# A change to a kernel

A Trainium2 kernel in raw Bass. Each change is traced through the code before it is run; then its result is given, and at the end why.

## The inputs

From the reference program:

~~~python
D_MODEL = 1024
BATCH = 1
SEQ = 512
DEPTH = 2
DEC_BATCH = 8
DEC_SEQ = 4
PAST_LEN = 2048
PAGE_SIZE = 128
HEAD_DIM = 64
N_Q_HEADS = 12
N_KV_HEADS = 4
GQA_GROUP = N_Q_HEADS // N_KV_HEADS
WINDOW = 128
Q_BLOCK = WINDOW
ROPE_THETA = 10000.0
CONV_CH = N_Q_HEADS * HEAD_DIM
CONV_W = 3
N_MEM = 256
N_X_HEADS = 4
X_DIM = N_X_HEADS * HEAD_DIM
D_FF = 4 * D_MODEL
N_MIXERS = 2
N_ATT_LAYERS = (DEPTH + 1) // 2
N_CONV_LAYERS = DEPTH // 2
ATT_IN = N_Q_HEADS * HEAD_DIM + 2 * N_KV_HEADS * HEAD_DIM + X_DIM
CONV_IN = 3 * CONV_CH + X_DIM
MIX_OUT = CONV_CH + X_DIM
EPS = 1e-6
NEG = -1e30
kernel_name = "hybrid_swa_sink_shortconv_memxattn_step"
_drawn_inputs = setup_inputs
def setup_inputs(seed: int = 0) -> dict:
    key = jax.random.key(seed)
    ks = jax.random.split(key, 24)
    f32 = jnp.float32
    def nrm(k, shape, scale=1.0):
        return jax.random.normal(k, shape, f32) * scale
    def gain(k, shape):
        return 1.0 + 0.05 * jax.random.normal(k, shape, f32)
    return {
        "x_prompt": nrm(ks[0], (BATCH, SEQ, D_MODEL)),
        "x_sample": nrm(ks[1], (DEC_BATCH, DEC_SEQ, D_MODEL)),
        "mem_prompt": nrm(ks[2], (BATCH, N_MEM, D_MODEL)),
        "cache_swa_k": nrm(ks[3], (N_ATT_LAYERS, DEC_BATCH, WINDOW, N_KV_HEADS, HEAD_DIM)),
        "cache_swa_v": nrm(ks[4], (N_ATT_LAYERS, DEC_BATCH, WINDOW, N_KV_HEADS, HEAD_DIM)),
        "state_conv": nrm(ks[5], (N_CONV_LAYERS, DEC_BATCH, CONV_W - 1, CONV_CH)),
        "cache_mem_k": nrm(ks[6], (DEPTH, DEC_BATCH, N_MEM, N_X_HEADS, HEAD_DIM)),
        "cache_mem_v": nrm(ks[7], (DEPTH, DEC_BATCH, N_MEM, N_X_HEADS, HEAD_DIM)),
        "norm_mix": gain(ks[8], (DEPTH, D_MODEL)),
        "w_in_att": nrm(ks[9], (N_ATT_LAYERS, D_MODEL, ATT_IN), D_MODEL ** -0.5),
        "q_norm_att": gain(ks[10], (N_ATT_LAYERS, HEAD_DIM)),
        "k_norm_att": gain(ks[11], (N_ATT_LAYERS, HEAD_DIM)),
        "sinks": nrm(ks[12], (N_ATT_LAYERS, N_Q_HEADS), 0.5),
        "w_in_conv": nrm(ks[13], (N_CONV_LAYERS, D_MODEL, CONV_IN), D_MODEL ** -0.5),
        "conv_w": nrm(ks[14], (N_CONV_LAYERS, CONV_W, CONV_CH), CONV_W ** -0.5),
        "norm_mem": gain(ks[15], (DEPTH, D_MODEL)),
        "w_mem_kv": nrm(ks[16], (DEPTH, D_MODEL, 2 * X_DIM), D_MODEL ** -0.5),
        "q_norm_x": gain(ks[17], (DEPTH, HEAD_DIM)),
        "k_norm_x": gain(ks[18], (DEPTH, HEAD_DIM)),
        "w_out": nrm(ks[19], (DEPTH, MIX_OUT, D_MODEL), MIX_OUT ** -0.5),
        "norm_mlp": gain(ks[20], (DEPTH, D_MODEL)),
        "w_up": nrm(ks[21], (DEPTH, D_MODEL, D_FF), D_MODEL ** -0.5),
        "w_down": nrm(ks[22], (DEPTH, D_FF, D_MODEL), D_FF ** -0.5),
    }
def setup_inputs(seed=0):
    import zlib
    import numpy as np
    out = dict(_drawn_inputs(seed))
    spreads = {}
    factors = {'q_norm_att': 5.609, 'sinks': 8.0, 'q_norm_x': 8.0}
    for name, (base, spread) in spreads.items():
        noise = np.random.default_rng([zlib.crc32(name.encode()), seed]).standard_normal(out[name].shape)
        drawn = base * np.exp(spread * noise) if base else spread * noise
        out[name] = __import__('jax').numpy.asarray(drawn.astype(out[name].dtype))
    for name, factor in factors.items():
        out[name] = (out[name] * factor).astype(out[name].dtype)
    return out
~~~

## The kernel

This version passes the check below. Parts that the changes do not touch are left out, as marked.

~~~python
from contextlib import ExitStack
import numpy as np
import concourse.bass as bass
from concourse import mybir
D = 1024
SEQ = 512
SB, ST = 8, 4
NS = SB * ST
NT = SEQ + NS
HALF = NT // 2
KC = D // 128
NMEM = 256
HD = 64
NQH, NKV, NXH = 12, 4, 4
GRP = NQH // NKV
# ... lines 16 to 18 left out
WROW = 2 * GRP * ST
# ... lines 20 to 22 left out
SCALE = HD ** -0.5
# ... lines 24 to 40 left out
C_MASKS = C_MASKP + 256
C_BLK = C_MASKS + 132
# ... lines 43 to 46 left out
def build_kernel(nc, xT, memT, wst, cst, rope, swakT, swav, xkT, xv, yT, o_kp, o_vp, o_cp, o_mk, o_mv,
# ... lines 48 to 58 left out
    X, _ = place("x_res", [128, KC, NT])
# ... lines 60 to 70 left out
    at_s = at_v + 2 * (SEQ + 8) * 4
# ... lines 72 to 87 left out
    pts, _ = place("pts", [128, 2, 4 * 4 * WROW], at=at_tmp + 2 * SB * (128 + WROW) * 4)
# ... lines 89 to 91 left out
    memv, _ = place("memv", [128, 2, 2, NXH * HD])
    vp, at_vp = place("vp", [128, 4, NKV * HD])
    vn, _ = place("vn", [128, NKV * HD])
# ... lines 95 to 97 left out
    vb, at_vb = place("vb", [128, SB, NKV * HD])
# ... lines 99 to 102 left out
    sm = [sm01[:, 0], sm01[:, 1], sm2[:, :, :]]
# ... lines 104 to 107 left out
    with ExitStack() as ctx:
        def sem(name):
            return ctx.enter_context(nc.semaphore(name))
        zps = [ctx.enter_context(nc.psum_tensor(f"zps{i}", [128, 2, 512], f32)) for i in range(2)]
        tps = ctx.enter_context(nc.psum_tensor("tps", [128, 2, 512], f32))
        ops = ctx.enter_context(nc.psum_tensor("ops", [128, 2, 512], f32))
# ... lines 114 to 118 left out
        ld = {n: sem("ld_" + n) for n in ("con", "con2", "mem0", "mem1", "x", "rope", "kt", "vb", "kx0", "kx1", "vx0", "vx1")}
# ... lines 120 to 129 left out
        g_s, g_max, g_sink, g_exp, g_p, g_t, g_pt, g_o, g_ohi, g_olo = (
# ... lines 131 to 148 left out
        def zp(slot, n=HALF):
            return zps[slot][:, :, 0:n]
# ... lines 151 to 157 left out
        NORMS = [("mem", l, c) for l in range(2) for c in range(2)]
# ... lines 159 to 164 left out
        def norm_src(n):
            kind, l, i = NORMS[n]
            return tmp[:, 4, i * 256:(i + 1) * 256] if kind == "mem" else Zs[l][:, i, :]
        def norm_gain(n):
            kind, l, i = NORMS[n]
            return 4 + l if kind == "mem" else (2 + l if kind == "qx" else (1 if i < 2 else 0))
        def norm_panel(n):
# ... lines 172 to 178 stand in the diff
        G_L1 = len(GR)
        GR += [("sx", 1, 0)] + [("xp", 1, h) for h in range(NXH)]
        def units(j):
            return {"swa": GRP, "xp": 4, "ss": 4, "sx": 1}[GR[j][0]]
        def width(j):
            kind, a, b = GR[j]
            return (128 if a == 0 else 256) if kind == "swa" else (132 if kind == "ss" else 256)
        def first_sink(j):
            kind, a, b = GR[j]
            return {"swa": 3 * b, "ss": NQH}.get(kind)
        def score_banks(j):
            return zps[j % 2] if j < G_L1 else tps
        J_SS = GR.index(("ss", 0, 0))
# ... lines 192 to 219 stand in the diff
                parts.append((lambda A, of: A[:, hp * 3:hp * 3 + 3, a * 128:(a + 1) * 128],
                              ops[:, hp, 0:384].rearrange("p (g t) -> p g t", g=3)))
# ... lines 222 to 228 stand in the diff
                    rows = ops[r:r + 64, c, 0:SB * WROW].rearrange("p (b f g t) -> p f g b t", b=SB, f=2, t=ST)
                    parts.append((lambda A, of, r=r, c=c: A[r:r + 64, c * GRP:(c + 1) * GRP, SEQ:NT].rearrange(
                        "p g (b t) -> p g b t", b=SB), rows[:, h % 2]))
                else:
                    rows = ops[r:r + 64, c, XCOL:512].rearrange("p (b k t) -> p b k t", b=SB, t=ST)
                    parts.append((lambda A, of, r=r, to=6 + c: samples(A, of, r, to), rows[:, :, h, :]))
            return parts
        O0_READY = [max(n for n in range(P_L0) if k in product_chunks(n)) + 1 for k in range(KC)]
        O1_ORDER = [0, 1, 2, 3, 4, 6, 7, 5]
        def at_s(j):
            return 4 + 3 * (j - G_L1)
        L1 = range(G_L1, len(GR))
        block = ctx.enter_context(nc.Block())
        @block.sync
        def _(sp):
            for i in range(2):
                sp.dma_start(memx[:, 4 * i:4 * i + 4, :], memT[:, 4 * i:4 * i + 4, :]).then_inc(ld[f"mem{i}"], 16)
# ... lines 246 to 254 left out
        def _(pe):
            tfree, ofree = [None], [None]
            def take(cell):
                if cell[0] is not None:
                    pe.wait_ge(*cell[0])
            def panel(q, p, hi, lo, c0=0, c1=NT, ready=None, guard=True, order=range(KC), between=None):
# ... lines 261 to 267 left out
                for j, k in enumerate(order):
# ... lines 269 to 275 left out
                    if j == KC - 1:
                        mm.then_inc(z_full[slot], 1)
                    if between is not None:
                        between(j)
            def colsum(n, cols):
# ... lines 281 to 284 left out
                for h in range(parts):
                    mm = pe.matmul(tps[:, h, 0:w], ones, pacc[:, h * w:(h + 1) * w], start=True, stop=True)
                mm.then_inc(s_full, 1)
                tfree[0] = (s_sd, n)
            def headsum(n):
# ... lines 290 to 293 left out
                for h in range(parts):
                    mm = pe.matmul(tps[:, h, 0:w], headones, tmp[:, n % 2, h * w:(h + 1) * w], start=True, stop=True)
                mm.then_inc(n_ms, 1)
                tfree[0] = (n_sd, n + 1)
            def swapped(r):
                pe.wait_ge(n_out, N_ATT + r + 1)
                take(ofree)
                for h in range(2):
                    mm = pe.matmul(ops[:, h, 0:HALF], swap, z0[:, r, h * HALF:(h + 1) * HALF], start=True, stop=True)
                mm.then_inc(r_sw, 1)
                ofree[0] = (r_out, r + 1)
            def turn_memv(n):
                l, c = n // 2, n % 2
                taken(pe, Q_MEM + l, 2 + c)
                take(ofree)
                for t in range(2):
                    mm = pe.transpose(ops[:, t, 0:128], tmp[:, 5, c * 256 + t * 128:c * 256 + (t + 1) * 128], ident)
                mm.then_inc(v_t, 1)
                ofree[0] = (v_out, n + 1)
            def turn_v(c):
                taken(pe, Q_ATT + 2, 2 + c)
                take(ofree)
                for t in range(4):
                    pe.transpose(ops[:, 0, t * 128:(t + 1) * 128], z0[:, 10 + c, t * 128:(t + 1) * 128], ident)
                pe.transpose(ops[0:NS, 1, 0:128], z0[:, 10 + c, SEQ:NT], ident).then_inc(v_t, 1)
                ofree[0] = (v_out, 5 + c)
            def scores(j):
                kind, a, b = GR[j]
                s = score_banks(j)
                if j < 2:
                    for p in (2, 3):
                        taken(pe, Q_OUT0 - 1, p)
                if j < G_L1 and j >= 2:
                    pe.wait_ge(g_max, j - 1)
                if j >= G_L1:
                    take(tfree)
                if j < 4:
                    pe.wait_ge(kz_rdy, 2)
                    pe.wait_ge(r_out, 5 if b < 2 else 8)
                for u in range(units(j)):
                    out = s[:, u // 2, (u % 2) * 256:(u % 2) * 256 + width(j)]
                    if kind == "swa":
                        mm = pe.matmul(out, z0[:, 2 + (b // 2) * 3 + u, a * 128:(a + 1) * 128],
                                       kz[:, b, max(a - 1, 0) * 128:(a + 1) * 128], start=True, stop=True)
                    elif kind == "xp":
                        pe.wait_ge(n_out, N_QX[a] + 2)
                        mm = pe.matmul(out, Zs[a][:, (8 if a == 0 else 0) + b // 2, u * 128:(u + 1) * 128],
                                       memkz[:, a, b, :], start=True, stop=True)
                    elif kind == "ss":
                        pe.wait_ge(kt_new, 2)
                        pe.wait_ge(qp_rdy, 1)
                        for bb in range(4):
                            at = u * 4 * (128 + WROW) + bb * 128
                            mm = pe.matmul(out, qwin.rearrange("p k r -> p (k r)")[:, at:at + 128],
                                           kt[:, u // 2, u % 2 * 4 + bb, :], start=(bb == 0), stop=(bb == 3))
                    else:
                        pe.wait_ge(qp_rdy, 2 + a)
                        for hb in range(2):
                            pe.wait_ge(ld[f"kx{hb}"], 16 * (a + 1))
                            for hp in range(2):
                                for bb in range(4):
                                    c = (hb * 4 + bb) * 128
                                    mm = pe.matmul(out, (qpad0, qpad1)[a][:, hp, c:c + 128], kxs[hb][:, hp, bb, :],
                                                   start=(hb == 0 and hp == 0 and bb == 0),
                                                   stop=(hb == 1 and hp == 1 and bb == 3))
                mm.then_inc(g_s, 1)
            def turn_p(j):
                pe.wait_ge(g_p, j + 1)
                take(tfree)
                for u in range(units(j)):
                    for t in range(width(j) // 128):
                        mm = pe.transpose(tps[:, t, u * 128:(u + 1) * 128], sm[j % 3][:, u, t * 128:(t + 1) * 128], ident)
                    if GR[j][0] == "ss":
                        mm = pe.transpose(tps[0:NS, 1, u * 128:(u + 1) * 128], sm[j % 3][:, u, 160:192], ident)
                mm.then_inc(g_t, 1)
# ... lines 369 to 414 stand in the diff
                    for hp in hps:
                        for t in range(2):
                            mm = pe.matmul(ops[:, hp, XCOL + s_ * 16:XCOL + s_ * 16 + 16],
                                           vxs[s_ // 4][:, t, s_ % 4, hp * 128:(hp + 1) * 128],
                                           probs[:, t, s_ * 16:s_ * 16 + 16], start=(t == 0), stop=(t == 1))
                return mm
            def attention_0():
                for j in range(G_L1 + 3):
                    if j < G_L1:
                        scores(j)
                    if j == 0:
                        turn_v(1)
                    if 0 <= j - 2 < G_L1:
# ... lines 428 to 433 stand in the diff
                        panel(q0, 0, *act_hl[l], ready=ready, order=order)
                    else:
                        panel(q0 + m // 4, m % 4, *act_hl[l])
            def mlp_group(q, l, u0, first=None, stat=None):
                for m in range(8):
                    panel(q + m // 4, m % 4, *act_hl[1 - l], ready=first if m == 0 else None)
# ... lines 440 to 443 left out
            def mlp(q0, l, first, stat):
                mlp_group(q0, l, 32 * l, first, stat)
# ... lines 446 to 449 left out
            pe.wait_ge(ld["con2"], 16)
# ... lines 451 to 461 left out
            for i in range(12):
                panel(Q_ATT + i // 4, i % 4, *act_hl[0], ready=normed(0) if i == 0 else None)
                if i == 0:
                    turn_memv(3)
                    colsum(2, NT)
                if 1 <= i <= 10:
                    headsum(N_ATT + i - 1)
                if 2 <= i <= 9:
                    swapped(i - 2)
                if i == 11:
                    turn_v(0)
            attention_0()
            out_proj(Q_OUT0, 0, lambda k: (g_olo, O0_READY[k]), range(KC))
            mlp(Q_MLP0, 0, normed(1), 3)
            def between_sx(k):
                mm = values_sx(1, (k,), (0, 1))
                if k == SB - 1:
                    mm.then_inc(g_o, 1)
            for i in range(20):
                panel(Q_CONV + i // 4, i % 4, *act_hl[1], ready=normed(2) if i == 0 else None,
                      between=between_sx if i == at_s(J_SX[1]) + 4 else None)
# ... lines 483 to 486 left out
                for j in L1:
                    if i == at_s(j) + 2:
                        turn_p(j)
                    if i == at_s(j) + 3 and j != J_SX[1]:
                        values(j)
                for j in L1:
                    if i == at_s(j):
                        scores(j)
# ... lines 495 to 497 left out
        def _(dve):
            chained = [0]
            def link(ins):
                chained[0] += 1
                ins.then_inc(ch, 1)
# ... lines 503 to 509 left out
            def take_scaled(q, p, out, cols=NT):
                full(dve, q, p)
                if cols > 512:
                    ins = dve.tensor_tensor(halves(out), zp(p % 2), halves(rstd[:, :]), ALU.mult)
                else:
                    ins = dve.tensor_tensor(out, zps[p % 2][:, 0, 0:cols], rstd[:, 0:cols], ALU.mult)
                ins.then_inc(z_free[p % 2], 1)
# ... lines 517 to 520 left out
            def head_norm(n):
# ... lines 522 to 527 left out
                if kind == "mem":
                    dve.wait_ge(mkz_zero, 1)
                    for hf in range(2):
                        r = slice(64 * hf, 64 * hf + 64)
                        ins = dve.scalar_tensor_tensor(out=memkz[r, l, 2 * i + hf, :], in0=src[r],
                                                       scalar=hgain(norm_gain(n), r.start, r.stop),
                                                       in1=tmp[r, 3, 0:cols], op0=ALU.mult, op1=ALU.mult)
                else:
                    ins = dve.scalar_tensor_tensor(out=src, in0=src, scalar=hgain(norm_gain(n)), in1=tmp[:, 3, :],
                                                   op0=ALU.mult, op1=ALU.mult)
                ins.then_inc(n_out, 1)
            def rotary_sin(r):
# ... lines 540 to 542 left out
                dve.tensor_tensor(halves(tmp[:, 5, :]), ops[:, :, 0:HALF], halves(cs[:, 1, :]), ALU.mult).then_inc(r_sin, 1)
            def spread_keys(r):
                dve.wait_ge(r_out, r + 1)
                dve.wait_ge(kz_zero, 1)
                for hf in range(2):
                    s = slice(64 * hf, 64 * hf + 64)
                    ins = dve.tensor_copy(kz[s, 2 * r + hf, :], z0[s, r, 0:SEQ])
                ins.then_inc(kz_rdy, 1)
            def turned_v(n):
                dve.wait_ge(v_t, n + 1)
                if n < 4:
                    l, c = n // 2, n % 2
                    dve.tensor_copy(memv[:, l, :, c * 128:(c + 1) * 128], ops[:, :, 0:128]).then_inc(v_out, 1)
                else:
                    c = n - 4
                    link(dve.tensor_copy(vp[:, :, c * 128:(c + 1) * 128], ops[:, 0, :].rearrange("p (t d) -> p t d", t=4)))
                    dve.tensor_copy(vn[0:NS, c * 128:(c + 1) * 128], ops[0:NS, 1, 0:128]).then_inc(v_out, 1)
# ... lines 560 to 569 left out
            def maxes(j):
                kind, a, b = GR[j]
                n, w = units(j), width(j)
                dve.wait_ge(g_s, j + 1)
                if j >= 3:
                    dve.wait_ge(g_t, j - 2)
                n0 = first_sink(j)
                for u in range(n):
                    s = score_banks(j)[:, u // 2, (u % 2) * 256:(u % 2) * 256 + w]
                    if kind == "swa":
                        mask = con[:, C_MASKP + 256 - w:C_MASKP + 256]
                    elif kind == "ss":
                        mask = con[:, C_MASKS:C_MASKS + 132]
                    else:
                        mask = con[:, C_ZERO:C_ZERO + 1].broadcast_to([128, w])
                    first = 3.0e38 if n0 is None else nsink[:, n0 + u:n0 + u + 1]
                    ins = dve.tensor_tensor_reduce(out=sm[j % 3][:, u, 0:w], in0=s, in1=mask, scale=-SCALE, scalar=first,
                                                   op0=ALU.add, op1=ALU.min, accum_out=st[:, j % 3, 0, u:u + 1])
                ins.then_inc(g_max, 1)
                if n0 is not None:
                    dve.wait_ge(g_max, j + 1)
                    dve.tensor_tensor(st[:, j % 3, 2, 0:n], st[:, j % 3, 0, 0:n], nsink[:, n0:n0 + n],
                                      ALU.subtract).then_inc(g_sink, 1)
            def normalise(j):
                kind = GR[j][0]
                n, w, b = units(j), width(j), j % 3
                dve.wait_ge(g_exp, j + 1)
                total = st[:, b, 1, 0:n]
                if first_sink(j) is not None:
                    link(dve.tensor_tensor(st[:, b, 3, 0:n], total, st[:, b, 2, 0:n], ALU.add))
                    total = st[:, b, 3, 0:n]
                link(dve.reciprocal(st[:, b, 4, 0:n], total))
                for u in range(n):
                    ins = dve.tensor_scalar(sm[b][:, u, 0:w], sm[b][:, u, 0:w], st[:, b, 4, u:u + 1], None, ALU.mult)
                if kind == "ss":
                    link(ins)
                    for u in range(n):
                        own = sm[b][:, u, 128:132].unsqueeze(1).broadcast_to([128, SB, ST])
                        blk = con[:, C_BLK + u % 2 * SB:C_BLK + (u % 2 + 1) * SB].unsqueeze(2).broadcast_to([128, SB, ST])
                        ins = dve.tensor_tensor(sm[b][:, u, 160:192].rearrange("p (b t) -> p b t", b=SB), own, blk, ALU.mult)
                ins.then_inc(g_p, 1)
            def product_lo(n):
                dve.wait_ge(g_ohi, n + 1)
                hi, lo = act_hl[0]
                for dst, src in product_parts(n):
                    ins = dve.tensor_tensor(dst(lo, 0), src, dst(hi, 0).bitcast(f32), ALU.subtract)
                ins.then_inc(g_olo, 1)
            def attention_0():
                for j in range(G_L1 + 4):
                    if j < G_L1:
                        maxes(j)
                    if j == 0:
# ... lines 622 to 629 stand in the diff
                    residual(q0, m)
                    taken(dve, q0 + m // 4, m % 4)
                    norm_lo(n, m, norm)
            def hidden_lo(l, u, m):
# ... lines 634 to 637 left out
            def mlp_group(q, l, u0, first=False, stat=None, then=None):
                for m in range(8):
# ... lines 640 to 643 left out
                    if m >= 2 or not first:
# ... lines 645 to 667 left out
            dve.wait_ge(ld["con"], 16)
            dve.wait_ge(ld["mem0"], 16)
# ... lines 670 to 691 left out
            dve.wait_ge(ld["rope"], 16)
            dve.wait_ge(ld["con2"], 16)
            for i in range(12):
# ... lines 695 to 700 left out
                if 2 <= i <= 9:
                    rotary_sin(i - 2)
                if 1 <= i <= 10:
                    head_norm(N_ATT + i - 1)
                if i in (3, 4):
                    spread_keys(i - 3)
                if i == 11:
                    turned_v(4)
            attention_0()
            dve.wait_ge(b_out, 16)
            out_proj(Q_OUT0, 1, 2)
            mlp(Q_MLP0, 0, 3, (2, 1))
            for i in range(20):
# ... lines 714 to 719 left out
                else:
# ... lines 721 to 725 left out
                    if what == 1:
# ... lines 727 to 733 left out
                        dve.tensor_tensor(v[:, 2:SEQ + 2], tmp[:, 4, 0:SEQ], tmp[:, 5, 0:SEQ], ALU.mult)
                        link(dve.tensor_tensor(sconv[:, c, :, 2:ST + 2], by_b(tmp[:, 4, SEQ:NT]), by_b(tmp[:, 5, SEQ:NT]), ALU.mult))
                        y, ys = tmp[:, 0, 0:SEQ], by_b(tmp[:, 0, SEQ:NT])
                        dve.tensor_copy(tails[:, c, :], v[:, SEQ:SEQ + 2]).then_inc(c_tail, 1)
# ... lines 738 to 762 left out
        def _(act):
# ... lines 764 to 774 left out
            def root(src, dst, mean_of, sem_in, n, sem_out, free):
# ... lines 776 to 778 left out
                act.activation(dst, src, ACT.Sqrt, bias=eps, scale=1.0 / mean_of).then_inc(sem_out, 1)
# ... lines 780 to 792 left out
            def norm_hi(n, k, norm):
                copy(act_hl[NORM_TO[n]][0][:, k, :], X[:, k, :], scale=gain(norm, k)).then_inc(a_his, 1)
            def exps(j):
                b, n, w = j % 3, units(j), width(j)
                act.wait_ge(g_max, j + 1)
                for u in range(n):
                    ins = act.activation(sm[b][:, u, 0:w], sm[b][:, u, 0:w], ACT.Exp, bias=st[:, b, 0, u:u + 1],
                                         scale=-1.0, accum_out=st[:, b, 1, u:u + 1])
                if first_sink(j) is not None:
                    act.wait_ge(g_sink, sum(first_sink(i) is not None for i in range(j + 1)))
                    ins = act.activation(st[:, b, 2, 0:n], st[:, b, 2, 0:n], ACT.Exp)
                ins.then_inc(g_exp, 1)
            def probs_out(j):
                kind, a, g = GR[j]
# ... lines 807 to 809 left out
                if kind == "ss":
                    own = (lambda ap, r: ap.rearrange("p (u r) -> p u r", r=r)[:, :, 0:4 * WROW])
                    copy(own(pts[:, 0, :], 4 * WROW), own(tps[:, 0, :], 128))
                    ins = copy(own(pts[0:NS, 1, :], 4 * WROW), own(tps[0:NS, 1, :], 128))
                elif j == J_SX[0]:
                    ins = copy(ptx[:, :, :], tps[:, :, 0:128])
                elif width(j) == 128:
                    ins = copy(pt[:, b, 0, 0:n], tps[:, 0, 0:n])
                else:
                    ins = copy(pt[:, b, :, 0:n], tps[:, :, 0:n])
                ins.then_inc(g_pt, 1)
            def product_out(n):
                act.wait_ge(g_o, n + 1)
                if n == P_L0:
                    act.wait_ge(vn_out, 32)
                for dst, src in product_parts(n):
                    ins = copy(dst(act_hl[0][0], 0) if n < P_L0 else dst(ocross, 6), src)
                ins.then_inc(g_ohi, 1)
            def attention_0():
                for j in range(G_L1 + 4):
                    if 0 <= j - 2 < G_L1:
# ... lines 831 to 838 stand in the diff
                    taken(act, q0 + m // 4, m % 4)
                    norm_hi(n, m, norm)
            def mlp_group(q, l, u0, first=False, stat=None, then=None, last=False):
                for m in range(8):
# ... lines 843 to 846 left out
                    if m >= 2 or not first:
# ... lines 848 to 851 left out
                for m in range(8):
                    split_next(q + (2 + m // 4), m % 4)
                    if then is not None:
                        taken(act, q + 2 + m // 4, m % 4)
                        norm_hi(then[0], m, then[1])
                    if last:
                        taken(act, q + 2 + m // 4, m % 4)
                        act.dma_start(yT[:, m, :], X[:, m, :]).then_inc(y_out, 16)
            def mlp(q0, l, stat, then, last):
                mlp_group(q0, l, 32 * l, first=l == 0, stat=stat)
                with act.Fori(1, GROUPS - 1) as g:
                    mlp_group(g * 4 + q0, l, g * 8 + 32 * l)
                mlp_group(q0 + 4 * (GROUPS - 1), l, 32 * l + 8 * (GROUPS - 1), then=then, last=last)
            def memory_hi(l, k):
                copy(act_hl[1][0][:, k, l * NMEM:(l + 1) * NMEM], memx[:, k, :], scale=gain(4 + l, k)).then_inc(m_hi, 1)
            act.dma_start(con[:, 0:C_IDENT], cst[:, 0:C_IDENT]).then_inc(ld["con"], 16)
            act.wait_ge(ld["con"], 16)
            act.wait_ge(ld["mem0"], 16)
            for k in range(4):
                memory_hi(0, k)
            act.wait_ge(ld["mem1"], 16)
            act.dma_start(con[:, C_IDENT:C_N], cst[:, C_IDENT:C_N]).then_inc(ld["con2"], 16)
            act.dma_start(X[:, :, :], xT).then_inc(ld["x"], 16)
            act.dma_start(cs[:, :, :], rope).then_inc(ld["rope"], 16)
            for k in range(4, KC):
                memory_hi(0, k)
            split_hi(0, 0, first=True)
            memory_hi(1, 0)
            memory_hi(1, 1)
            split_hi(0, 1, first=True)
            act.wait_ge(ld["con2"], 16)
# ... lines 883 to 885 left out
            act.wait_ge(ld["x"], 16)
# ... lines 887 to 895 left out
            for i in range(12):
                split_next(Q_ATT + i // 4, i % 4)
                if i == 0:
                    root_tokens(2, NT)
                if i < 10:
                    square(N_ATT + i)
                if 1 <= i <= 10:
                    root_heads(N_ATT + i - 1)
            attention_0()
            act.wait_ge(b_out, 16)
            out_proj(Q_OUT0, 1, 2)
            mlp(Q_MLP0, 0, 3, (2, 1), False)
            for i in range(20):
                split_next(Q_CONV + i // 4, i % 4)
# ... lines 910 to 913 left out
                if i in (1, 2):
                    root_heads(N_QX[1] + i - 1)
                for j in L1:
                    if i == at_s(j):
# ... lines 918 to 925 stand in the diff
                if c < 6:
                    act.wait_ge(c_o, c + 1)
                copy(act_hl[1][0][:, c, :], oconv[:, c, :] if c < 6 else ocross[:, c - 6, :]).then_inc(c_hi, 1)
# ... lines 929 to 933 left out
        def _(pool):
            n_chain = [0]
            def link(ins):
                n_chain[0] += 1
                ins.then_inc(pool_ch, 1)
                pool.wait_ge(pool_ch, n_chain[0])
            def sum_squares(n, src, cols, before):
                if n > 1:
                    pool.wait_ge(s_full, n - 1)
                for k in range(KC):
                    before(k)
                    x = src[:, k, 0:cols]
                    if k == 0:
                        link(pool.tensor_tensor(pacc[:, 0:cols], x, x, ALU.mult))
                        continue
                    link(pool.tensor_tensor(psq[:, 0:cols], x, x, ALU.mult))
                    ins = pool.tensor_tensor(pacc[:, 0:cols], pacc[:, 0:cols], psq[:, 0:cols], ALU.add)
                    if k < KC - 1:
                        link(ins)
                ins.then_inc(sq_acc, 1)
                pool.wait_ge(sq_acc, n)
            def spread_queries(src, dst):
                for h in range(4):
                    r = slice(64 * (h % 2), 64 * (h % 2) + 64)
                    ins = pool.tensor_copy(dst[r, h // 2, :].rearrange("p (b r) -> p b r", r=144)[:, :, h * 4:h * 4 + 4],
                                           src(h // 2)[r, SEQ:NT].rearrange("p (b t) -> p b t", b=SB))
                ins.then_inc(qp_rdy, 1)
            pool.memset(memkz[:, :, :, :], 0.0).then_inc(mkz_zero, 1)
            for i in range(2):
                pool.wait_ge(ld[f"mem{i}"], 16)
# ... lines 964 to 968 left out
            pool.wait_ge(ld["x"], 16)
            sum_squares(2, X, NT, lambda k: None)
            pool.dma_start(vb[:, :, :], swav).then_inc(ld["vb"], 16)
# ... lines 972 to 974 left out
            pool.dma_start(kt[:, :, :, 0:128], swakT).then_inc(ld["kt"], 16)
# ... lines 976 to 978 left out
            pool.wait_ge(ld["rope"], 16)
# ... lines 980 to 987 left out
            pool.wait_ge(ld["kt"], 16)
            for hp in range(2):
                pool.tensor_copy(kt[:, hp, :, 128:132], z0[:, hp, SEQ:NT].rearrange("p (b t) -> p b t", b=SB)).then_inc(kt_new, 1)
# ... lines 991 to 993 left out
            for c in range(6):
                for hf in range(2):
                    r, at = slice(64 * hf, 64 * hf + 64), (hf * GRP + c % GRP) * ST
                    ins = pool.tensor_copy(qwin[r, c // GRP * SB:(c // GRP + 1) * SB, at:at + ST],
                                           z0[r, 2 + c, SEQ:NT].rearrange("p (b t) -> p b t", b=SB))
            ins.then_inc(qp_rdy, 1)
            pool.wait_ge(kt_new, 2)
            pool.dma_start(o_ks, kt[:, :, :, ST:132]).then_inc(ks_out, 16)
            pool.dma_start(o_kp, z0[:, 0:2, SEQ - 128:SEQ]).then_inc(b_out, 16)
            pool.wait_ge(ld["vb"], 16)
            pool.dma_start(o_vs.rearrange("b s d -> s b d"), vb[ST:128, :, :]).then_inc(vs_out, 16)
            pool.wait_ge(v_out, 6)
            pool.dma_start(o_vn, vn[0:NS, :]).then_inc(vn_out, 16)
            pool.dma_start(o_vp, vp[:, 3, :]).then_inc(vn_out, 16)
            pool.wait_ge(g_s, J_SS + 1)
            pool.wait_ge(ks_out, 16)
            pool.dma_start(kxs[0][:, :, :, :], xkT[0, 0]).then_inc(ld["kx0"], 16)
# ... lines 1011 to 1017 stand in the diff
                if l == 1:
                    pool.wait_ge(n_out, N_QX[1] + 2)
                    pool.memset(qpad1[:, :, :], 0.0).then_inc(pz, 1)
                    pool.wait_ge(pz, 3)
                    spread_queries(lambda hp: z1[:, hp, :], qpad1)
                pool.wait_ge(g_s, J_SX[l] + 1)
                for i in range(2):
                    pool.dma_start(vxs[i][:, :, :, :], xv[l, i]).then_inc(ld[f"vx{i}"], 16)
                if l == 0:
                    for i in range(2):
                        for h in range(NXH):
# ... lines 1029 to 1035 stand in the diff
                    sum_squares(4, X, NT, lambda k: taken(pool, Q_CONV - 2 + k // 4, k % 4))
            pool.wait_ge(c_tail, CONVC)
            pool.dma_start(o_cp, tails[:, :, :]).then_inc(b_out, 16)
            pool.dma_start(o_cs, sconv[:, :, :, ST:ST + 2]).then_inc(b_out, 16)
# ... lines 1040 to 1043 left out
def kernel(**inputs):
# ... lines 1045 to 1051 left out
    order = [(2 * hp + hf) * GRP + g for hp in range(2) for g in range(GRP) for hf in range(2)]
    qcols = np.concatenate([np.arange(h * HD, (h + 1) * HD) for h in order])
    c0, c1, c2 = NQH * HD, (NQH + NKV) * HD, (NQH + 2 * NKV) * HD
    wa = x["w_in_att"][0]
    parts = [x["w_mem_kv"][0], x["w_mem_kv"][1],
             np.concatenate([wa[:, c0:c1], wa[:, qcols], wa[:, c2:], wa[:, c1:c2]], axis=1),
             np.concatenate([x["w_out"][0][qcols], x["w_out"][0][c0:]], axis=0)]
# ... lines 1059 to 1076 left out
    heads = [x["q_norm_att"][0], x["k_norm_att"][0], x["q_norm_x"][0], x["q_norm_x"][1], x["k_norm_x"][0], x["k_norm_x"][1]]
# ... lines 1078 to 1089 left out
    key = np.arange(256)[None, :]
    con[:, C_MASKP:C_MASKP + 256] = np.where((key > p[:, None]) & (key <= p[:, None] + 128), 0.0, NEG / SCALE)
    t, key = (p % ST)[:, None], np.arange(132)[None, :]
# ... lines 1093 to 1129 left out
    vp = r["o_vp"].reshape(1, 1, 128, NKV, HD)
# ... lines 1131 to 1138 left out
~~~

## The check

Each version is built for the chip and then run in the instruction-level simulator with its race detector on. The run must end, and the outputs must be finite and agree with the reference within bounds. A version can fail by a data race, a semaphore race, a deadlock, NaN or inf, wrong values, a read of memory that it has not written, or a refusal by the build. The simulator fills memory that was never written with NaN and refuses most reads of bytes that still belong to an earlier tile. The race detector takes semaphore waits and drains, with what follows from them, as order. Queue order serves between TensorE's matmuls and transposes, except in the row-tile case below; on another engine it does not order a compute instruction's write after an earlier compute instruction's read, whatever the distance. It also counts as data races, when nothing orders them, two engines on one PSUM bank and 32-partition quadrant, reads included; two matmuls from different row tiles of one tiling mode into one bank and quadrant; and two Pool instructions in which different Q7 cores both read or both write the same 16 partitions, the cores being counted from each operand's start partition. A wait on an engine's compute instruction covers its earlier compute instructions. Most reads of SBUF or PSUM bytes last written under another tensor's name are refused, padding included.

## Change 1, to the kernel above

~~~diff
--- before.py
+++ after.py
@@ -172,7 +172,7 @@
             kind, l, i = NORMS[n]
             q0 = {"mem": l, "att": Q_ATT, "qx": Q_ATT if l == 0 else Q_CONV}[kind]
             return q0 + i // 4, i % 4
-        GR = [("swa", blk, kv) for blk in range(SEQ // 128) for kv in range(NKV)]
+        GR = [("swa", blk, kv) for blk in range(SEQ // 128) for kv in ((2, 3, 0, 1) if blk == 1 else range(NKV))]
         GR.insert(4, ("ss", 0, 0))
         GR.insert(11, ("sx", 0, 0))
         GR += [("xp", 0, h) for h in range(NXH)]
@@ -192,28 +192,40 @@
         J_SX = [GR.index(("sx", l, 0)) for l in range(2)]
         WITH_SX = range(J_SX[0] + 1, J_SX[0] + 5)
         assert [GR[j][2] for j in WITH_SX] == [2, 3, 0, 1]
+        assert [GR[j][2] for j in (J_SS - 1, J_SS + 1, J_SS + 4, J_SS + 5)] == [3, 2, 1, 0]
         PRODUCT, last_use, prod_need = [], [None, None], {}
-        for j, (kind, a, b) in enumerate(GR):
-            if j == J_SX[0]:
-                continue
-            pair = kind in ("swa", "xp")
-            banks = [(b // 2) % 2] if pair else [0, 1]
-            if not pair or b % 2 == 0:
-                prod_need[j] = max([last_use[k] for k in banks if last_use[k] is not None], default=None)
-            if not pair or b % 2 == 1:
+        def add_product(key, banks, first=True, last=True):
+            if first:
+                prod_need[key] = max([last_use[k] for k in banks if last_use[k] is not None], default=None)
+            if last:
                 for k in banks:
                     last_use[k] = len(PRODUCT)
-                PRODUCT.append(j)
+                PRODUCT.append(key)
+        for j, (kind, a, b) in enumerate(GR):
+            if kind in ("swa", "xp"):
+                add_product(GR[j], [b // 2], b % 2 == 0, b % 2 == 1)
+            if j in (J_SS, J_SS + 4):
+                hp = (j - J_SS) // 4
+                add_product(("ss", 0, hp), [hp])
+            if j == J_SX[1]:
+                add_product(GR[j], [0, 1])
+        def products_at(j):
+            keys = [GR[j]] if GR[j][0] in ("swa", "xp") and GR[j][2] % 2 == 1 or j == J_SX[1] else []
+            if j in (J_SS, J_SS + 4):
+                keys.append(("ss", 0, (j - J_SS) // 4))
+            return [PRODUCT.index(key) for key in keys]
         XCOL = 512 - 16 * SB
-        P_L0 = sum(j < G_L1 for j in PRODUCT)
+        P_L0 = len(PRODUCT) - 3
         def out_of_banks(n):
             return (g_olo, n + 1) if n < P_L0 else (g_ohi, n + 1)
+        def with_sx(n):
+            return PRODUCT[n] in [GR[j] for j in WITH_SX]
         def product_chunks(n):
-            kind, a, b = GR[PRODUCT[n]]
-            own = list(range(b // 2 * 3, b // 2 * 3 + 3)) + ([6 + b // 2] if PRODUCT[n] in WITH_SX else [])
-            return {"swa": own, "xp": (6 + b // 2,), "ss": range(6), "sx": (6, 7)}[kind]
+            kind, a, b = PRODUCT[n]
+            own = list(range(b // 2 * 3, b // 2 * 3 + 3)) + ([6 + b // 2] if with_sx(n) else [])
+            return {"swa": own, "xp": (6 + b // 2,), "ss": range(b * 3, b * 3 + 3), "sx": (6, 7)}[kind]
         def product_parts(n):
-            kind, a, b = GR[PRODUCT[n]]
+            kind, a, b = PRODUCT[n]
             hp = b // 2
             parts = []
             if kind == "swa":
@@ -222,7 +234,7 @@
             if kind == "xp":
                 parts.append((lambda A, of: A[:, 6 + hp - of, 0:SEQ], ops[:, hp, 0:SEQ]))
             samples = (lambda A, of, r, to: A[r:r + 64, to - of, SEQ:NT].rearrange("p (b t) -> p b t", b=SB))
-            heads = {"ss": range(4), "sx": range(4), "swa": range(2 * hp, 2 * hp + 2) if PRODUCT[n] in WITH_SX else []}
+            heads = {"ss": (2 * b, 2 * b + 1), "sx": range(4), "swa": (2 * hp, 2 * hp + 1) if with_sx(n) else ()}
             for h in heads.get(kind, []):
                 c, r = h // 2, 64 * (h % 2)
                 if kind == "ss":
@@ -369,46 +381,48 @@
                 tfree[0] = (g_pt, j + 1)
             def values(j):
                 kind, a, b = GR[j]
-                if j == J_SX[0]:
+                if kind in ("ss", "sx"):
                     return
                 pe.wait_ge(g_pt, j + 1)
                 if j < 2:
                     pe.wait_ge(v_out, 6)
                     take(ofree)
-                if prod_need.get(j) is not None:
-                    pe.wait_ge(*out_of_banks(prod_need[j]))
+                if prod_need.get(GR[j]) is not None:
+                    pe.wait_ge(*out_of_banks(prod_need[GR[j]]))
                 probs = pt[:, j % 2]
                 r = 64 * (b % 2)
                 if kind == "swa":
                     tiles = [0] if a == 0 else [a - 1, a]
                     for i, t in enumerate(tiles):
-                        mm = pe.matmul(ops[r:r + 64, (b // 2) % 2, 0:384], vp[:, t, b * 64:(b + 1) * 64],
+                        mm = pe.matmul(ops[r:r + 64, b // 2, 0:384], vp[:, t, b * 64:(b + 1) * 64],
                                        probs[:, i, 0:384], start=(i == 0), stop=(i == len(tiles) - 1))
-                elif kind == "xp":
+                else:
                     for i in range(2):
-                        mm = pe.matmul(ops[r:r + 64, (b // 2) % 2, 0:SEQ], memv[:, a, i, b * 64:(b + 1) * 64],
+                        mm = pe.matmul(ops[r:r + 64, b // 2, 0:SEQ], memv[:, a, i, b * 64:(b + 1) * 64],
                                        probs[:, i, :], start=(i == 0), stop=(i == 1))
-                elif kind == "ss":
-                    pe.wait_ge(ld["vb"], 16)
-                    for hp in range(2):
-                        c0 = hp * SB * WROW
-                        pe.matmul(ops[:, hp, 0:SB * WROW], vn[0:NS, hp * 128:(hp + 1) * 128],
-                                  pts[0:NS, 1, c0:c0 + SB * WROW], start=True, stop=False, skip_group_check=True)
-                        for bb in range(SB):
-                            mm = pe.matmul(ops[:, hp, bb * WROW:(bb + 1) * WROW], vb[:, bb, hp * 128:(hp + 1) * 128],
-                                           pts[:, 0, c0 + bb * WROW:c0 + (bb + 1) * WROW],
-                                           start=False, stop=(bb == SB - 1), skip_group_check=True)
                 if j in WITH_SX:
                     part = (j - WITH_SX[0]) % 2
                     mm = values_sx(0, range(4 * part, 4 * part + 4), [b // 2])
-                if j in PRODUCT:
+                if b % 2 == 1:
                     mm.then_inc(g_o, 1)
+            def values_ss(hp):
+                pe.wait_ge(g_pt, J_SS + 1)
+                pe.wait_ge(ld["vb"], 16)
+                pe.wait_ge(*out_of_banks(prod_need[("ss", 0, hp)]))
+                c0 = hp * SB * WROW
+                pe.matmul(ops[:, hp, 0:SB * WROW], vn[0:NS, hp * 128:(hp + 1) * 128],
+                          pts[0:NS, 1, c0:c0 + SB * WROW], start=True, stop=False, skip_group_check=True)
+                for bb in range(SB):
+                    mm = pe.matmul(ops[:, hp, bb * WROW:(bb + 1) * WROW], vb[:, bb, hp * 128:(hp + 1) * 128],
+                                   pts[:, 0, c0 + bb * WROW:c0 + (bb + 1) * WROW],
+                                   start=False, stop=(bb == SB - 1), skip_group_check=True)
+                mm.then_inc(g_o, 1)
             def values_sx(l, samples, hps):
                 j = J_SX[l]
                 probs = (ptx[:, :, :], pt[:, j % 2])[l]
                 pe.wait_ge(g_pt, j + 1)
                 if l == 1 and samples[0] == 0:
-                    pe.wait_ge(*out_of_banks(prod_need[j]))
+                    pe.wait_ge(*out_of_banks(prod_need[GR[j]]))
                 for hb in sorted({s_ // 4 for s_ in samples}):
                     pe.wait_ge(ld[f"vx{hb}"], 16 * (l + 1))
                 for s_ in samples:
@@ -428,6 +442,8 @@
                         turn_p(j - 2)
                     if 0 <= j - 3 < G_L1:
                         values(j - 3)
+                    if j - 3 in (J_SS, J_SS + 4):
+                        values_ss((j - 3 - J_SS) // 4)
             def out_proj(q0, l, ready, order):
                 for m in range(8):
                     if m == 0:
@@ -622,8 +638,9 @@
                         turned_v(5)
                     if 0 <= j - 1 < G_L1:
                         normalise(j - 1)
-                    if 0 <= j - 4 < G_L1 and j - 4 in PRODUCT:
-                        product_lo(PRODUCT.index(j - 4))
+                    if 0 <= j - 4 < G_L1:
+                        for n in products_at(j - 4):
+                            product_lo(n)
             def out_proj(q0, n, norm):
                 for m in range(8):
                     split_next(q0 + m // 4, m % 4)
@@ -831,8 +848,9 @@
                         probs_out(j - 2)
                     if j < G_L1:
                         exps(j)
-                    if 0 <= j - 3 < G_L1 and j - 3 in PRODUCT:
-                        product_out(PRODUCT.index(j - 3))
+                    if 0 <= j - 3 < G_L1:
+                        for n in products_at(j - 3):
+                            product_out(n)
             def out_proj(q0, n, norm):
                 for m in range(8):
                     split_next(q0 + m // 4, m % 4)
@@ -918,8 +936,9 @@
                         exps(j)
                     if i == at_s(j) + 2:
                         probs_out(j)
-                    if i == at_s(j) + (4 if j == J_SX[1] else 3) and j in PRODUCT:
-                        product_out(PRODUCT.index(j))
+                    if i == at_s(j) + (4 if j == J_SX[1] else 3):
+                        for n in products_at(j):
+                            product_out(n)
             full(act, Q_OUT1 - 1, 3)
             act.wait_ge(g_ohi, len(PRODUCT))
             for n, c in enumerate(O1_ORDER):
@@ -1011,7 +1030,7 @@
             pool.memset(qpad0[:, :, :], 0.0).then_inc(pz, 1)
             pool.wait_ge(pz, 2)
             spread_queries(lambda hp: z0[:, 8 + hp, :], qpad0)
-            pool.wait_ge(g_o, PRODUCT.index(J_SS) + 1)
+            pool.wait_ge(g_o, PRODUCT.index(("ss", 0, 1)) + 1)
             pool.wait_ge(vs_out, 16)
             pool.dma_start(kxs[1][:, :, :, :], xkT[0, 1]).then_inc(ld["kx1"], 16)
             for l in range(2):
@@ -1029,7 +1048,7 @@
                             r = slice(64 * (h % 2), 64 * (h % 2) + 64)
                             pool.dma_start(o_mk[i, h], memkz[r, i, h, :]).then_inc(stored, 16)
                         pool.dma_start(o_mv[i], memv[:, i, :, :]).then_inc(stored, 16)
-                    pool.wait_ge(g_o, PRODUCT.index(WITH_SX[-1]) + 1)
+                    pool.wait_ge(g_o, PRODUCT.index(GR[WITH_SX[-1]]) + 1)
                     for i in range(2):
                         pool.dma_start(kxs[i][:, :, :, :], xkT[1, i]).then_inc(ld[f"kx{i}"], 16)
                     sum_squares(3, X, NT, lambda k: taken(pool, Q_OUT0 + k // 4, k % 4))
~~~

### Trace

1. Hunks in order.
 - `GR`: block 1 now runs kv 2, 3, 0, 1. The inserts at 4 (`ss`) and 11 (`sx`) stay.
 - Bookkeeping: a second assert; `PRODUCT` now holds keys; `ss` becomes two products, one for each bank of `ops`; `prod_need` is indexed by key; `products_at`, `with_sx` and `P_L0 = len(PRODUCT) - 3` are new.
 - `product_parts`: the `ss` heads become `(2 * b, 2 * b + 1)`.
 - PE `values`: returns for `ss` and `sx`. The new `values_ss(hp)` writes bank hp of `ops`, reads `pts`, `vb` and `vn`, and increments `g_o`.
 - PE `attention_0`: `values_ss` is called after `values(j - 3)` when j-3 is `J_SS` or `J_SS + 4`.
 - DVE and ACT: loops over `products_at` for `g_olo` and `g_ohi`.
 - Pool: the wait before the `kxs[1]` load moves to the index of `("ss", 0, 1)`; the wait for `WITH_SX[-1]` goes by key.

2. `GR` by hand.
 - 0 to 3: block 0, kv 0 to 3. 4: `ss`. 5 to 8: block 1, kv 2, 3, 0, 1. 9, 10: block 2, kv 0, 1. 11: `sx`. 12, 13: block 2, kv 2, 3. 14 to 17: block 3. 18 to 21: `xp` of layer 0. `G_L1` = 22. 22: `sx` of layer 1. 23 to 26: `xp`.
 - `J_SS` = 4 and `J_SX` = [11, 22]. `WITH_SX` covers 12 to 15 with kv [2, 3, 0, 1], so the first assert holds.
 - The new assert looks at 3, 5, 8, 9: kv 3, 2, 1, 0. It holds, so the build does not stop there.

3. `PRODUCT` by hand.
 - 0: swa(0,1). 1: swa(0,3). 2: ss half 0, need 0. 3: swa(1,3), opened by j = 5 with need 1. 4: swa(1,1), opened by j = 7 with need 2. 5: ss half 1, need 3. 6: swa(2,1), need 4. 7: swa(2,3), need 5. 8 and 9: block 3. 10 and 11: `xp`. 12 to 14: `sx` and two `xp` of layer 1.
 - The length is 15 and `P_L0` = 12, which matches twelve products up to j = 21.

4. Does the order in which PE raises `g_o` agree with that numbering?
 - `values(1)` gives 1, `values(3)` gives 2, `values_ss(0)` at trip 7 gives 3, `values(6)` at trip 9 gives 4, `values(8)` at trip 11 gives 5, and `values_ss(1)`, also at trip 11, gives 6.
 - `products_at(8)` returns [4, 5], with the swa key first, on ACT and DVE alike. The numbers agree.

5. Can `values_ss(0)` write bank 0 while ACT or DVE still reads it?
 - It waits for `out_of_banks(0)` = (`g_olo`, 1). DVE raises that after subtracting from bank 0, and DVE itself waited for `g_ohi` 1. Product 1 may still be being read, but that is bank 1.
 - `values(7)` returns to bank 0 after `g_olo` 3. `values_ss(1)` enters bank 1 after `g_olo` 4. `values(12)` enters bank 1 after `g_olo` 6.
 - The Trainium skill's PSUM page makes a collision a matter of bank and quadrant. With these waits no two engines share one here.

6. Do the accumulation flags still work with the halves apart?
 - `vn` with `start=True` covers columns 0 to 191 (`SB * WROW` = 8 × 24), and eight matmuls of 24 columns with `start=False` then add inside them.
 - No other group is opened in that bank between them, because the nine instructions are consecutive on PE. This closes.

7. Are the addresses in `product_parts` right for half b?
 - b = 1 gives heads 2 and 3, so c = 1 and r = 0 and 64. It reads `ops[r:r+64, 1, 0:192]` and writes chunks 3 to 5 of columns `SEQ:NT`. `product_chunks` gives range(3, 6), the same chunks.

8. `pts` and `vb` are now read until trip 11 instead of trip 7. Who reuses them?
 - Pool waits for `g_o` before filling `kxs[1]`: `pool.wait_ge(g_o, PRODUCT.index(("ss", 0, 1)) + 1)`, that is `g_o` ≥ 6. Before the change the wait was for index 2, so `g_o` ≥ 3. The placement lines of `kxs` are left out, but the wait protects the later reads of `vb` whatever overlaps.
 - Placement of other tenants of `tmp` is partly left out; no printed line inside attention writes `pts` after `probs_out(4)`.

9. The later wait must be held against the consumer of that load. Which trip needs `kxs[1]`?
 - `scores(11)` is the `sx` group with a = 0. It runs `for hb in range(2): pe.wait_ge(ld[f"kx{hb}"], 16 * (a + 1))`, so for hb = 1 PE waits until `ld["kx1"]` is 16.
 - The first increment of `ld["kx1"]` is the load `xkT[0, 1]` on Pool, which stands behind `pool.wait_ge(g_o, 6)`. The other printed load of `kxs[1]`, `xkT[1, i]`, comes later on the same queue.

10. PE trip 11, in code order: `scores(11)`, `turn_p(9)`, `values(8)`, then `values_ss(1)` because 11 - 3 = 8 = `J_SS + 4`.
 - When PE reaches `scores(11)`, the last increment it issued to `g_o` was that of `values(6)` at trip 9. Trip 10 runs `values(7)`, kv 0, which increments nothing. So `g_o` is 4 at most.
 - Increments 5 and 6 both stand behind `scores(11)` on the PE queue.
 - Pool needs 6 before it issues the load; PE needs the load before it can produce 5 and 6. Each waits for the other.

11. Could PE pass the stuck wait by reordering?
 - The skill's TensorE page limits reordering to LDWEIGHTS pulled ahead, with matmuls starting and completing in program order. Here PE stands at a semaphore wait, and the increments belong to later matmuls. Nothing else raises `g_o` in the printed code.
 - With the old wait of 3, raised at trip 7, the load had four trips to arrive. The change removed that slack and turned it into a cycle.

12. Are the remaining waits sound?
 - `values(9)` at trip 12 needs `g_olo` 5 from DVE trip 12, whose `maxes(12)` needs only `scores(12)`, earlier in PE's trip 12. That would be fine.
 - `values(7)` at trip 10 needs `g_olo` 3 from DVE trip 8. That is fine too.
 - The `WITH_SX[-1]` wait is `g_o` ≥ 9, raised at trip 18, and layer 1's `sx` scores come long after it.

13. Weighing. Bank sharing, product order and accumulation close on `out_of_banks` and the PE order. The wait on `g_o` 6 in front of the `kxs[1]` load, against `scores(11)` waiting for `ld["kx1"]`, is a cycle that no schedule avoids, and it is met at trip 11 of layer 0's attention. No earlier race is seen in the printed lines. The forecast is a hang: PE stands in `scores(11)`, Pool stands before the second half of the memory keys, and the other engines stop behind them.

Verdict before the run: it deadlocks (chance of passing: 3 in 100).

### Result

The version deadlocked.

~~~text
DeadlockException: Deadlock detected!
simulate(): machine quiescent with 49 timeline(s) still parked — deadlock:
  core 0 I-1249: parked on SemWait { wait: SyncWait { sync_type: semaphore, id: 119, ant_name: Some("ld_kx1"), wait_mode: sem_ge_imm, wait_value: Some(16), wait_reg: None }, receive_overhead_ns: 29 }
  core 0 I-7253: parked on SemWait { wait: SyncWait { sync_type: semaphore, id: 148, ant_name: Some("g_s"), wait_mode: sem_ge_imm, wait_value: Some(12), wait_reg: None }, receive_overhead_ns: 11 }
  core 0 I-8693: parked on SemWait { wait: SyncWait { sync_type: semaphore, id: 153, ant_name: Some("g_t"), wait_mode: sem_ge_imm, wait_value: Some(10), wait_reg: None }, receive_overhead_ns: 8 }
[cut]
~~~

## Trying a fix

Step 10 found it: `ld_kx1` at 16 is PE in `scores(11)`, and `g_s` at 12 is its missing increment. A repair must issue `values_ss(1)` before trip 11; offset 3 is the earliest slot after bank 1's pair whose `g_olo` wait closes.

~~~diff
--- before.py
+++ after.py
@@ -205,6 +205,6 @@
             if kind in ("swa", "xp"):
                 add_product(GR[j], [b // 2], b % 2 == 0, b % 2 == 1)
-            if j in (J_SS, J_SS + 4):
-                hp = (j - J_SS) // 4
+            if j in (J_SS, J_SS + 3):
+                hp = (j - J_SS) // 3
                 add_product(("ss", 0, hp), [hp])
             if j == J_SX[1]:
@@ -212,6 +212,6 @@
         def products_at(j):
             keys = [GR[j]] if GR[j][0] in ("swa", "xp") and GR[j][2] % 2 == 1 or j == J_SX[1] else []
-            if j in (J_SS, J_SS + 4):
-                keys.append(("ss", 0, (j - J_SS) // 4))
+            if j in (J_SS, J_SS + 3):
+                keys.append(("ss", 0, (j - J_SS) // 3))
             return [PRODUCT.index(key) for key in keys]
         XCOL = 512 - 16 * SB
@@ -443,6 +443,6 @@
                     if 0 <= j - 3 < G_L1:
                         values(j - 3)
-                    if j - 3 in (J_SS, J_SS + 4):
-                        values_ss((j - 3 - J_SS) // 4)
+                    if j - 3 in (J_SS, J_SS + 3):
+                        values_ss((j - 3 - J_SS) // 3)
             def out_proj(q0, l, ready, order):
                 for m in range(8):
~~~

Half 1 becomes product 4, raised at trip 10, so Pool waits for `g_o` 5 and loads `kxs[1]` before `scores(11)` needs it. Its bank wait, `g_olo` 4, comes from DVE trip 10, which needs only `scores(10)`. Product 5, swa(1,1), follows at trip 11, and `values(9)` gets `g_olo` 6 in DVE trip 12. The open pair in bank 0 is untouched. Left-out placements of `pts` tenants remain the risk, a small one. Chance of passing: 88 in 100.

The patched version passed the check.

The run confirms that the cycle is gone and that the order of banks and products passes; it was not on a chip. The patch cures the fault and gives up one trip of the distance between the halves. DVE trip 10 does not need "only `scores(10)`": it also waits for `g_t` 8, `g_exp` 10 and `g_ohi` 4, all raised in time. Nor must the call come before trip 11: by the printed waits it could also stand ahead of `scores(11)` in that trip, numbered before swa(1,1). That form was not run.

## Why change 1 failed

The deciding rule comes from the code: a queue cannot pass a wait whose release depends on an increment that it issues later. Before the change both halves were one product, raised at trip 7, so the index in Pool's wait pointed to work well ahead of the `sx` scores. A chip would hang as well: the Trainium skill's page on hangs lists unsatisfiable semaphore waits as a cause.

The trace in hindsight. Step 10 decided it, with step 9 naming the load and its waiter. One side remark is wrong. Step 12 says "`maxes(12)` needs only `scores(12)`", but `maxes` also runs `dve.wait_ge(g_t, j - 2)`, which is 10 for j = 12 and is raised by `turn_p(9)` in trip 11. The conclusion there stands apart from the hang. Step 8 rested partly on left-out placements. The failing run exercised the bank and accumulation checks of steps 5 and 6 only up to PE's stop in `scores(11)`, before `values_ss(1)` and `values(12)`. The patched version ran both, with half 1 one trip earlier, and passed.

To carry over. When a change splits a product and moves its second half to a later trip, recount each wait that used the old product's index, and check that no earlier instruction on the producing queue needs what that wait releases.
